# A change to a kernel

A Trainium2 kernel in Tile. Each change is traced through the code before it is run; then its result is given, and at the end why.

## The inputs

From the reference program:

~~~python
D_MODEL = 1024
BATCH = 1
SEQ = 1024
DEPTH = 1
CHUNK = 64
Q_BLOCK = 128
PLE_DIM = 256
GDN_HEADS = 4
GDN_DK = 128
GDN_DV = 128
GDN_CONV = 4
MLA_HEADS = 4
MLA_NOPE = 128
MLA_ROPE = 64
MLA_V = 128
MLA_Q_LORA = 384
MLA_KV_LORA = 256
ROPE_THETA = 10000.0
D_FF = 2816
FFN_CONV = 3
ALPHA = (2.0 * DEPTH) ** 0.25
BETA = (8.0 * DEPTH) ** -0.25
NORM_EPS = 1e-6
GDN_QK = GDN_HEADS * GDN_DK
GDN_VW = GDN_HEADS * GDN_DV
D_IN = 2 * GDN_QK + 2 * GDN_VW + 2 * GDN_HEADS + MLA_Q_LORA + MLA_KV_LORA + MLA_ROPE
D_MIX = GDN_VW + MLA_HEADS * MLA_V
kernel_name = "hybrid_gdn_mla_convffn_deepnorm"
_drawn_inputs = setup_inputs
def setup_inputs(seed: int = 0) -> dict:
    key = jax.random.key(seed)
    ks = jax.random.split(key, 24)
    f32 = jnp.float32
    L = DEPTH
    def nrm(k, shape, scale):
        return jax.random.normal(k, shape, f32) * scale
    dt = jnp.exp(jax.random.uniform(ks[5], (L, GDN_HEADS), f32, math.log(1e-3), math.log(1e-1)))
    return {
        "x": nrm(ks[0], (BATCH, SEQ, D_MODEL), 1.0),
        "p": nrm(ks[1], (L, BATCH, SEQ, PLE_DIM), 1.0),
        "w_in": nrm(ks[2], (L, D_MODEL, D_IN), D_MODEL ** -0.5),
        "gdn_conv_w": nrm(ks[3], (L, GDN_CONV, 2 * GDN_QK + GDN_VW), GDN_CONV ** -0.5),
        "gdn_a_log": jnp.log(jax.random.uniform(ks[4], (L, GDN_HEADS), f32, 1.0, 16.0)),
        "gdn_dt_bias": dt + jnp.log(-jnp.expm1(-dt)),
        "gdn_norm_g": 1.0 + nrm(ks[6], (L, GDN_DV), 0.02),
        "mla_q_norm_g": 1.0 + nrm(ks[7], (L, MLA_Q_LORA), 0.02),
        "mla_w_q_up": nrm(ks[8], (L, MLA_Q_LORA, MLA_HEADS * (MLA_NOPE + MLA_ROPE)), MLA_Q_LORA ** -0.5),
        "mla_kv_norm_g": 1.0 + nrm(ks[9], (L, MLA_KV_LORA), 0.02),
        "mla_w_kv_up": nrm(ks[10], (L, MLA_KV_LORA, MLA_HEADS * (MLA_NOPE + MLA_V)), MLA_KV_LORA ** -0.5),
        "w_out": nrm(ks[11], (L, D_MIX, D_MODEL), BETA * D_MIX ** -0.5),
        "ln1_g": 1.0 + nrm(ks[12], (L, D_MODEL), 0.02),
        "ln1_b": nrm(ks[13], (L, D_MODEL), 0.02),
        "ffn_w_up": nrm(ks[14], (L, D_MODEL, 2 * D_FF), D_MODEL ** -0.5),
        "ffn_conv_w": nrm(ks[15], (L, FFN_CONV, 2 * D_FF), FFN_CONV ** -0.5),
        "ffn_conv_b": nrm(ks[16], (L, 2 * D_FF), 0.01),
        "ffn_w_down": nrm(ks[17], (L, D_FF, D_MODEL), BETA * D_FF ** -0.5),
        "ple_w_gate": nrm(ks[18], (L, D_MODEL, D_MODEL), D_MODEL ** -0.5),
        "ple_b_gate": nrm(ks[19], (L, D_MODEL), 0.01),
        "ple_w_proj": nrm(ks[20], (L, PLE_DIM, D_MODEL), BETA * PLE_DIM ** -0.5),
        "ln2_g": 1.0 + nrm(ks[21], (L, D_MODEL), 0.02),
        "ln2_b": nrm(ks[22], (L, D_MODEL), 0.02),
    }
def setup_inputs(seed=0):
    import zlib
    import numpy as np
    out = dict(_drawn_inputs(seed))
    spreads = {}
    factors = {'gdn_a_log': 2.87,
     'gdn_norm_g': 39.16,
     'mla_q_norm_g': 8.0,
     'mla_kv_norm_g': 8.0,
     'ln1_g': 2.844,
     'ln1_b': 2.722,
     'ffn_conv_b': 8.0,
     'ple_b_gate': 200.0,
     'ln2_g': 20.707,
     'ln2_b': 21.331}
    for name, (base, spread) in spreads.items():
        noise = np.random.default_rng([zlib.crc32(name.encode()), seed]).standard_normal(out[name].shape)
        drawn = base * np.exp(spread * noise) if base else spread * noise
        out[name] = __import__('jax').numpy.asarray(drawn.astype(out[name].dtype))
    for name, factor in factors.items():
        out[name] = (out[name] * factor).astype(out[name].dtype)
    return out
~~~

## The kernel

This version passes the check below. Parts that the changes do not touch are left out, as marked.

~~~python
import heapq
from contextlib import ExitStack
import numpy as np
import concourse.bass as bass
import concourse.tile as tile
from concourse import mybir
from concourse._compat import with_exitstack
F32 = mybir.dt.float32
F32R = mybir.dt.float32r
I32 = mybir.dt.int32
AF = mybir.ActivationFunctionType
ALU = mybir.AluOpType
AX = mybir.AxisListType
P = 128
SEQ = 1024
D = 1024
NH = 4
NTB = SEQ // P
NKT = D // P
D_FF = 2816
NFT = D_FF // P
O_Z = 1536
O_A = 2048
O_CQ = 2056
O_CKV = 2440
O_KR = 2696
ALPHA = 2.0 ** 0.25
# ... lines 28 to 36 stand in the diff
    utri = (i[:, None] <= i[None, :]).astype(np.float32)
    trist = (i[:, None] > i[None, :]).astype(np.float32)
    mask = np.where(i[None, :] <= i[:, None], 0.0, -BIG).astype(np.float32)
    ones = np.ones((P, P), np.float32)
    mats = np.concatenate([ident, utri, trist, ones, mask], axis=1)
    inv = (10000.0 ** (-np.arange(0, 64, 2, dtype=np.float64) / 64.0)).astype(np.float32)
    ang = np.arange(SEQ, dtype=np.float32)[None, :] * inv[:, None]
    cos = np.cos(ang.astype(np.float64)).astype(np.float32)
    sin = np.sin(ang.astype(np.float64)).astype(np.float32)
    rope = np.stack([np.tile(cos, (4, 1)), np.tile(sin, (4, 1))])
# ... lines 47 to 54 left out
):
    nc = tc.nc
    xf, pf, of = x[0], p[0, 0], out[0]
    cpool = ctx.enter_context(tc.tile_pool(name="cpool", bufs=1))
    sb = ctx.enter_context(tc.tile_pool(name="sb", bufs=1))
    tiny = ctx.enter_context(tc.tile_pool(name="tiny", bufs=2))
    psum = ctx.enter_context(tc.tile_pool(name="psum", bufs=2, space=bass.MemoryType.PSUM))
    BUFS = {"s": 45, "gt": 16, "gp": 10, "raw": 3, "whi": 3, "wlo": 3}
    def sbuf(tag, shape, name, dt=F32):
        return sb.tile(shape, dt, tag=tag, bufs=BUFS[tag], name=name)
    def S(name, shape=None, dt=F32):
        return sbuf("s", shape or [P, 512], name, dt)
    def SR(name, shape=None):
        return S(name, shape, F32R)
    def H(name, shape=None, dt=F32):
        return sbuf("gt", shape or [P, 512], name, dt)
    def HR(name, shape=None):
        return H(name, shape, F32R)
# ... lines 73 to 77 left out
    def wait(*aps):
        return max(0.0, max(ready.get(key(x[:] if not isinstance(x, bass.AP) else x), 0.0) for x in aps) - clock[0])
# ... lines 80 to 82 left out
    def hop():
        t, _, gen = heapq.heappop(events)
# ... lines 85 to 102 left out
    def book(engine, cost, delay, outs, ins):
        near = delay if engine == "pe" else 0.0
        at = max([clock[0], busy.get(engine, 0.0)]
                 + [ready.get(k, 0.0) - (near if writer.get(k) is engine else 0.0) for k in outs + ins])
# ... lines 107 to 109 left out
        for k in outs + ins:
            used[k] = max(used.get(k, 0.0), at + cost + delay)
        return at + cost
    class Engine:
        def __init__(self, engine, fixed, rate, pinned=True):
            self.engine, self.fixed, self.rate, self.pinned = engine, fixed, rate, pinned
        def __getattr__(self, name):
            f = getattr(self.engine, name)
            def call(*a, **k):
# ... lines 119 to 121 left out
                aps = [(n, x if isinstance(x, bass.AP) else x[:]) for n, x in list(enumerate(a)) + list(k.items())
                       if isinstance(x, bass.AP) or hasattr(x, "tensor")]
                outs, ins_ = ([key(x) for n, x in aps if (n in (0, "out", "accum_out")) == o] for o in (True, False))
                shape = aps[0][1].shape
                if name == "dma_start":
                    end = book(self.engine, 0.5, 0.0, [], ins_ + outs)
                    busy["dma"] = max(busy.get("dma", 0.0), end + 0.6) + int(np.prod(shape)) / 9e4
                    for x in outs + ins_:
                        used[x] = busy["dma"] + 1.0
                    for x in outs:
                        ready[x] = used[x]
                else:
                    book(self.engine, self.fixed + int(np.prod(shape[1:])) * self.rate, 0.12, outs, ins_)
            return call
    act, dve, sync = Engine(nc.scalar, 0.09, 0.00085), Engine(nc.vector, 0.07, 0.00105), Engine(nc.sync, 0.0, 0.0)
    pool = Engine(nc.gpsimd, 0.15, 0.0019, False)
    def on_pe(ins, cost, o, *ops):
        clock[0] = book("pe", cost, 0.15, [key(o)], [key(x) for x in ops])
        if pins[1]:
            tc.keep_in_program_order(ins)
    def mm(o, a, b, start=True, stop=True):
        n = int(np.prod(b.shape[1:]))
        k = 1.0 if b.dtype == F32R else 4.0
        on_pe(nc.tensor.matmul(o, a, b, start=start, stop=stop), max((k - 1.0) * a.shape[-1] / 1900.0, n * k / 2370.0), o, a, b)
    def tr(o, a, i):
        on_pe(nc.tensor.transpose(o, a, i), 0.107, o, a)
    def bank(tag, shape, name):
        y = psum.tile(shape, F32, tag=tag, name=name)
        k = key(y[:])
        banks[tag].append(k)
        ready[k] = used.get(banks[tag].pop(0), 0.0)
        return y
    def room(*tags):
        return max(0.0, max(used.get(banks[t][0], 0.0) for t in tags) - clock[0])
    def A(name):
        return bank("A", [P, 1024], name)
    def B(name, shape=None):
        return bank("B", shape or [P, 512], name)
    def G(name, shape=None):
        return bank("G", shape or [P, 512], name)
    def T(name, n, dt=F32):
        return tiny.tile([P, n], dt, tag=name, name=name, bufs=1 if n >= 32 else 3)
    def f32(ap):
        return ap.bitcast(F32)
    def split(hi, lo, src, sub=None):
        act.copy(hi, src)
        (sub or dve).tensor_tensor(lo, src, f32(hi), op=ALU.subtract)
    def load_w(src, shape, name):
        raw = sbuf("raw", shape, f"{name}_raw")
        if not isinstance(src, (list, tuple)):
            src = [(raw, src)]
        else:
            src = [(f(raw), s) for f, s in src]
        for d, s in src:
            sync.dma_start(out=d, in_=s)
        return raw
    def split_w(src, shape, name, sub=None):
        raw = load_w(src, shape, name)
        hi = sbuf("whi", shape, f"{name}_hi", F32R)
        lo = sbuf("wlo", shape, f"{name}_lo", F32R)
        split(hi, lo, raw, sub)
        return hi, lo
    def prepare(w, src, shape, name, tags=("raw", "whi", "wlo")):
        raw = load_w(src, shape, name)
        yield wait(raw)
        hi = sbuf(tags[1], shape, f"{name}_hi", F32R)
        act.copy(hi, raw)
        yield wait(hi)
        lo = sbuf(tags[2], shape, f"{name}_lo", F32R)
        dve.tensor_tensor(lo, raw, f32(hi), op=ALU.subtract)
        w += [hi, lo]
    def mm3(outs, nk, w_hi, w_lo, r_hi, r_lo, order=((0,), (1,), (2,))):
        parts = (w_hi, r_hi), (w_lo, r_hi), (w_hi, r_lo)
        steps = [(k, *parts[n]) for ns in order for k in range(nk) for n in ns]
        for i, o in enumerate(outs):
            for j, (k, w, r) in enumerate(steps):
                settle(w(k), r(k, i))
                mm(o, w(k), r(k, i), start=j == 0, stop=j == len(steps) - 1)
                go()
    def rsqrt(y, v, n, e=None):
        e = e or dve
        a = T(f"rs_a{n}", n)
        e.tensor_scalar(y.bitcast(I32), v.bitcast(I32), -0.5, float(0x5F3759DF), op0=ALU.mult, op1=ALU.add)
        for _ in range(3):
            e.tensor_tensor(a, v, y, op=ALU.mult)
            e.tensor_tensor(a, a, y, op=ALU.mult)
            e.tensor_scalar(a, a, -0.5, 1.5, op0=ALU.mult, op1=ALU.add)
# ... lines 209 to 212 left out
    def load_x(t):
        y = sbuf("gp", [P, 1024], f"xr{t}")
        sync.dma_start(out=y, in_=xf[t * P:(t + 1) * P])
        xr.append(y)
# ... lines 217 to 239 left out
    w_of = [[] for _ in jobs]
    def prepare_job(j):
        name, cols = jobs[j]
        src, at = [], 0
        for c0, n in cols:
            src.append((lambda raw, at=at, n=n: raw[:, :, at:at + n], w_in_v[:, :, c0:c0 + n]))
            at += n
        yield from prepare(w_of[j], src, [P, NKT, at], name)
# ... lines 248 to 256 left out
    rows1 = S("rows1", [54, P])
# ... lines 258 to 261 left out
    xh = [[None, None] for _ in range(NKT)]
    xl = [[None, None] for _ in range(NKT)]
    def split_x(hf, k, ps):
        xh[k][hf], xl[k][hf] = SR(f"xh{k}{hf}"), SR(f"xl{k}{hf}")
        split(xh[k][hf], xl[k][hf], ps)
    first = [B("xT00"), G("xT01"), B("xT02"), G("xT03"), A("xT04"), A("xT05")]
    pieces = [first[k] if k < 4 else first[4 + k % 2][:, k // 6 * 512:k // 6 * 512 + 512] for k in range(NKT)]
    nc.vector.memset(junk, 0.0)
    for _ in range(8):
        mm(pieces[3][:, 0:P], junk, junk)
    for t in range(4):
        for k in range(NKT):
            tr(pieces[k][:, t * P:(t + 1) * P], xr[t][:, k * P:(k + 1) * P], ident)
    for _ in range(16):
# ... lines 276 to 281 left out
    def second_half():
        yield wait(*xr[4:])
        for k in range(NKT):
            ps = (B, G)[k % 2](f"xT1{k}")
# ... lines 286 to 292 left out
    def vectors():
        yield max(wait(rows1), room("B"))
        pv = B("pv1", [P, 54])
# ... lines 296 to 298 left out
    def run_half(j, ps, hf):
        until(lambda: len(w_of[j]) == 2 and xh[-1][hf] is not None)
        hi, lo = w_of[j]
        m = hi.shape[2]
        mm3([ps[0:m, hf * 512:hf * 512 + 512]], NKT, lambda k: hi[:, ks[k]], lambda k: lo[:, ks[k]],
            lambda k, i: xh[ks[k]][hf], lambda k, i: xl[ks[k]][hf], ((0, 1), (2,)) if j == 0 else ((0,), (1,), (2,)))
    def run_job(j, post):
        ps = A(jobs[j][0])
        for hf in range(2):
# ... lines 308 to 310 left out
        for hf in range(2):
# ... lines 312 to 316 left out
    krr = [S("krr0", [64, 512]), S("krr1", [64, 512])]
    abT = [S("abT0", [8, 512]), S("abT1", [8, 512])]
    done = set()
    def post_rab(hf, ps):
        c = slice(hf * 512, hf * 512 + 512)
        act.copy(abT[hf], ps[64:72, c])
        act.copy(krr[hf], ps[0:64, c])
        if hf == 1:
            spawn(gates())
    def gates():
        yield max(wait(*abT), room("B"))
        abp = B("abp", [P, NTB, 8])
# ... lines 329 to 335 left out
        act.activation(bexp, abp[:, :, 4:8], AF.Exp, scale=-1.0)
        dve.tensor_scalar_add(bexp, bexp, 1.0)
        dve.reciprocal(beta, bexp)
        dve.tensor_tensor(xa, abp[:, :, 0:4], gab[:, None, 0:4].broadcast_to([P, NTB, NH]), op=ALU.add)
# ... lines 340 to 345 left out
        dve.tensor_scalar(tmp32, z2, 2.0 / 15.0, 2.0 / 13.0, op0=ALU.mult, op1=ALU.add)
# ... lines 347 to 350 left out
        dve.scalar_tensor_tensor(tmp32, xa, 0.0, tmp32, op0=ALU.max, op1=ALU.add)
# ... lines 352 to 354 left out
        yield max(wait(g_t), room("B"))
        cum = B("cum", [P, 3, NTB * NH])
        g_flat = g_t.rearrange("p t h -> p (t h)")
        mm(cum[:, 0], utri, g_flat, start=True, stop=True)
        mm(cum[:, 1], trist, g_flat, start=True, stop=True)
        mm(cum[:, 2], ones, g_flat, start=True, stop=True)
        act.activation(gs[:, 2:5].rearrange("p a t h -> p a (t h)"), cum, AF.Exp)
        dve.scalar_tensor_tensor(nbe, beta, -1.0, egc, op0=ALU.mult, op1=ALU.mult)
        done.add("gates")
    kd_d = tc.dram_tile([NTB, P, 512], F32, name="kd_d")
    et_d = tc.dram_tile([NTB, P, 512], F32, name="et_d")
    qv_d = tc.dram_tile([3, NH, P, SEQ], F32, name="qv_d")
    l_d = tc.dram_tile([NTB, NH, P * P], F32, name="l_d")
    tb_d = tc.dram_tile([P, 1024], F32, name="tb_d")
    ub_d = tc.dram_tile([P, 1024], F32, name="ub_d")
# ... lines 370 to 373 left out
    def sumsq(dst, ps):
        for h in range(NH):
            act.activation(junk, ps[:, h * P:(h + 1) * P], AF.Square, accum_out=dst[:, h:h + 1])
    hs = [slice(h * P, (h + 1) * P) for h in range(NH)]
    blk = [(t // 4, slice((t % 4) * P, (t % 4 + 1) * P)) for t in range(NTB)]
    def conv_half(f, y, ps, hf, then):
        taps = [vec1[:, (3 - i) * 12 + f:(3 - i) * 12 + f + 1] for i in range(4)]
        act.activation(y, ps[:, hf * 512:hf * 512 + 512], AF.Identity, scale=taps[0])
        yield wait(y)
        for i in range(1, 4):
            lo_t = i if hf == 0 else 0
            d, s = y[:, lo_t:512], ps[:, hf * 512 + lo_t - i:hf * 512 + 512 - i]
            dve.scalar_tensor_tensor(d, s, taps[i], d, op0=ALU.mult, op1=ALU.add)
# ... lines 387 to 389 left out
        act.activation(y, y, AF.Silu)
# ... lines 391 to 393 left out
    for h in range(NH):
        pair = sbuf("gp", [P, 2, 512], f"kt{h}")
        kt.append([pair[:, 0], pair[:, 1]])
    flat = lambda v: v.rearrange("p t h -> p (t h)")
    def post_k(h):
        def post(hf, ps):
            def then():
                done.add(f"k{h}{hf}")
# ... lines 402 to 404 left out
    l_pairs = [sbuf("gp", [P, 2, 512], f"l{j}") for j in range(NTB // 2)]
    lms = [l_pairs[t // 2][:, t % 2] for t in range(NTB)]
    ees = {}
    def decay(t):
        gg = [HR(f"gg{t}{i}") for i in range(2)]
# ... lines 410 to 413 left out
        tp = (B, G)[t % 2](f"tp{t}")
        mm(tp, identr, maskr.unsqueeze(1).broadcast_to([P, NH, P]), stop=False)
        for i, y in enumerate(gg):
            mm(tp, utrir, y, start=False, stop=i == 1)
# ... lines 418 to 471 left out
    def solve():
# ... lines 473 to 491 left out
        loads = []
# ... lines 493 to 500 left out
        yield wait(*loads)
        for j in range(NTB // 2):
            yield from inverse(j)
    def inverse(j):
# ... lines 505 to 521 left out
        yield max(wait(nw, ti), room("G"))
# ... lines 523 to 531 left out
        yield max(wait(u), room("B"))
# ... lines 533 to 541 left out
        yield max(wait(nw2, ti), room("G"))
# ... lines 543 to 554 left out
    def chunk(t):
        hf, c = blk[t]
# ... lines 557 to 560 left out
        yield max(wait(qc, et), room("B", "G"))
# ... lines 562 to 570 left out
        yield max(wait(ss, vc), room("B"))
# ... lines 572 to 577 left out
    def step(t):
        hf, c = blk[t]
# ... lines 580 to 583 left out
        if state is not None:
            yield max(wait(state, r), room("G"))
# ... lines 586 to 590 left out
        yield max(wait(r), room("G"))
# ... lines 592 to 596 left out
        if t < NTB - 1:
            yield max(wait(vn, kd), room("G"))
# ... lines 599 to 601 left out
            new = H(f"state{t}")
# ... lines 603 to 611 left out
    def chunk_out(t, qc, et, vn, state):
# ... lines 613 to 620 left out
        yield max(wait(o, vn), room("B"))
# ... lines 622 to 637 left out
        yield max(wait(o, zc), room("B"))
# ... lines 639 to 714 left out
    def query_factors():
        yield max(wait(tot["cq", 0], tot["cq", 1]), room("B"))
        token_factors("cq", q_f, 3 * P)
        pool.tensor_scalar(q_f, q_f, SCALE, 0.0, op0=ALU.mult, op1=ALU.add)
    def compress_norm():
        rs = T("c_rs", NTB)
        yield max(wait(tot["ckv", 0], tot["ckv", 1]), room("B"))
        token_factors("ckv", rs, 2 * P)
        yield wait(rs)
        for hf in range(2):
# ... lines 725 to 727 left out
        for hf in range(2):
            yield max(wait(tot["ckv", hf]), room("G"))
# ... lines 730 to 751 left out
        for hf in halves:
# ... lines 753 to 755 left out
        for hf in range(2):
# ... lines 757 to 761 left out
        for hf in range(2):
# ... lines 763 to 774 left out
        for hf in range(2):
# ... lines 776 to 783 left out
        ps = up_ps(f"qr{i}", 3, cqh, cql)
        y = [H(f"qr{i}{hf}") for hf in range(2)]
        for hf in range(2):
            act.copy(y[hf], ps[:, hf * 512:hf * 512 + 512])
        return y
    def rotate_queries(r, hf):
# ... lines 790 to 798 left out
        for i in range(2):
            hi, lo, y = HR(f"qrh{i}{hf}"), HR(f"qrl{i}{hf}"), (m, a)[i]
            yield wait(y)
            act.copy(hi, y)
            yield wait(hi)
            e.tensor_tensor(lo, y, f32(hi), op=ALU.subtract)
            yield wait(lo)
# ... lines 806 to 818 left out
    def prepare_up(name, what, i, tags=("raw", "whi", "wlo")):
        up_w[name] = []
        src, shape = what(i)
        spawn(prepare(up_w[name], src, shape, f"w{name}", tags))
    def ready_w(name):
        until(lambda: len(up_w[name]) == 2)
        return up_w.pop(name)
    def value_pair(h):
        wh, wl = ready_w(f"v{h}")
        values[h // 2] = []
        for t2 in range(NTB // 2):
            ps = (B, G)[t2 % 2](f"v_{h}_{t2}", [P, 2, 256])
            for tt in range(2):
                t = 2 * t2 + tt
                c = slice((t % 4) * P, (t % 4 + 1) * P)
                mm3([ps[:, tt]], 2, lambda k: ckh[k][t // 4][:, c], lambda k: ckl[k][t // 4][:, c],
                    lambda k, i: wh[:, k], lambda k, i: wl[:, k])
            v = sbuf("gp", [P, 2, 2, 256], f"v{h}_{t2}", F32R)
            split(v[:, 0], v[:, 1], ps)
            values[h // 2].append(v)
    def up_ps(name, nk, chi, clo):
        hi, lo = ready_w(name)
        ps = A(name)
        mm3([ps[:, 0:512], ps[:, 512:1024]], nk, lambda k: hi[:, k], lambda k: lo[:, k],
            lambda k, i: chi[k][i], lambda k, i: clo[k][i])
        return ps
    def up(name, nk, chi, clo):
        ps = up_ps(name, nk, chi, clo)
        oh, ol = [], []
        for hf in range(2):
            a, b = SR(f"{name}h{hf}"), SR(f"{name}l{hf}")
            split(a, b, ps[:, hf * 512:hf * 512 + 512])
            oh.append(a)
            ol.append(b)
# ... lines 853 to 856 left out
    ps0, ps1 = A("rab"), A("k0")
    for hf in range(2):
# ... lines 859 to 876 left out
    ps2 = [A("cq1"), A("cq2")]
    for hf in range(2):
# ... lines 879 to 883 left out
        if hf == 0:
            load_rope(S)
# ... lines 886 to 895 left out
    rps.append(query_parts(1))
    for hf in range(2):
# ... lines 898 to 906 left out
    def softmax(h, qb, ps, y):
# ... lines 908 to 910 left out
        dve.tensor_reduce(mx, ps[:, 0:nk], axis=AX.X, op=ALU.max)
# ... lines 912 to 914 left out
        act.activation(y[:, 0:nk], ps[:, 0:nk], AF.Exp, bias=mx, scale=q_f[:, qb:qb + 1], accum_out=sm)
# ... lines 916 to 919 left out
        done.add(f"p{h}{qb}")
    def score(h, qb):
# ... lines 922 to 924 left out
        hf = qb // 4
        ps = A(f"s{h}_{qb}")
        for b in range((nk + 511) // 512):
            n = max(256, min(512, nk - 512 * b))
            o_ = ps[:, b * 512:b * 512 + n]
            mm(o_, qnh[hf][:, qs], knh[b][:, 0:n], stop=False)
            mm(o_, qnh[hf][:, qs], knl[b][:, 0:n], start=False, stop=False)
            mm(o_, qnl[hf][:, qs], knh[b][:, 0:n], start=False, stop=False)
            mm(o_, q_rot[h][hf][:, qs], k_hh[b][:, 0:n], start=False, stop=False)
            mm(o_, q_rot[h][hf][0:64, qs], k_ll[b][:, 0:n], start=False)
            go()
        y = sbuf(("whi", "wlo")[qb % 2], [P, 1024], f"p{h}_{qb}")
        spawn(softmax(h, qb, ps, y))
        prob[h, qb] = y
    def transposed(h, qq, j2):
        pt = (G, B, G)[j2 % 3](f"pt{h}_{qq}_{j2}", [P, 2, 256])
        a, b = HR(f"pth{h}_{qq}_{j2}", [P, 2, 256]), HR(f"ptl{h}_{qq}_{j2}", [P, 2, 256])
        last = j2 == qq
        for i in range(2):
            j = 2 * j2 + (1 - i if last else i)
# ... lines 945 to 947 left out
        w = slice(P if last else 0, 512)
        flat = [y.rearrange("p i q -> p (i q)")[:, w] for y in (a, b, pt)]
        if last:
            nc.gpsimd.memset(f32(a[:, 0, 0:P]), 0.0)
            nc.gpsimd.memset(f32(b[:, 0, 0:P]), 0.0)
        split(*flat)
        pts[h, qq, j2] = a, b
    def attended(h, qq, j2, ov):
        a, b = pts.pop((h, qq, j2))
        v, vs = values[h // 2][j2], slice((h % 2) * P, (h % 2 + 1) * P)
        for i in range(2):
            jj = 1 - i if j2 == qq else i
            for n, (w, r) in enumerate(((0, a), (1, a), (0, b))):
                mm(ov, v[:, w, jj, vs], r[:, i], start=j2 == i == n == 0, stop=j2 == qq and i == 1 and n == 2)
        go()
        if j2 == qq:
            y = H(f"ovs{h}_{qq}", [P, 256])
            act.copy(y, ov)
            sync.dma_start(out=mm_d[h, :, qq // 2, (qq % 2) * 256:(qq % 2) * 256 + 256], in_=y)
    def attend(h, qq):
        until(lambda: f"p{h}{2 * qq + 1}" in done)
        ov = B(f"ov{h}_{qq}", [P, 256])
        left = list(range(min(2, qq + 1)))
# ... lines 971 to 981 left out
    for n in range(len(rounds) + 2):
        a = attend(*rounds[n - 2]) if n >= 2 else iter(())
        next(a, None)
        if n < len(rounds):
            h, qq = rounds[n]
            if qq == 0 and h < NH - 1:
                if h == 1:
                    prepare_up("v2", src_v, 2, ("raw", "gt", "gt"))
                if h > 0:
                    prepare_up(f"kn{h + 1}", src_kn, h + 1, ("raw", "gt", "gt"))
            if qq == 1 and 0 < h < NH - 1:
                prepare_up(f"qn{h + 1}", src_qn, h + 1, ("raw", "gt", "gt"))
# ... lines 994 to 996 left out
        for _ in a:
# ... lines 998 to 1009 left out
    def broadcast_row(name, src, tag):
        y = sbuf(tag, [P, 2, 512], name)
        nc.sync.dma_start(out=y, in_=src.rearrange("o (h c) -> o h c", c=512).partition_broadcast(P).rearrange("p o h c -> p (o h) c"))
        return y
    def split_wide(name, src, tag):
        raw = sbuf("raw", [P, 2, 512], f"{name}_raw")
        nc.sync.dma_start(out=raw, in_=src)
        if tag == "s":
            parts = [(SR(f"{name}h{i}"), SR(f"{name}l{i}")) for i in range(2)]
        else:
            hi, lo = sbuf(tag, [P, 2, 512], f"{name}h", F32R), sbuf(tag, [P, 2, 512], f"{name}l", F32R)
            parts = [(hi[:, i], lo[:, i]) for i in range(2)]
        for i in range(2):
            split(*parts[i], raw[:, i])
        return parts
    def row_stats(st, r, i, width=512):
        dve.bn_stats(st[:, 6 * i:6 * i + 6], r.rearrange("p h c -> p (h c)")[:, i * width:(i + 1) * width])
    def row_factors(st, n, e=None):
        mv, v, rs = T("ln_mv", 2), T("ln_v", 1), T("ln_rs", 1)
        dve.bn_aggr(mv, st[:, 0:6 * n])
        def factor():
            (e or dve).tensor_scalar(v, mv[:, 1:2], EPS, 1.0, op0=ALU.add, op1=ALU.mult)
# ... lines 1032 to 1034 left out
    def layer_norm(r, g, b, e=None):
# ... lines 1036 to 1041 left out
        act.activation(r, r, AF.Identity, scale=rs, bias=nm)
        dve.tensor_mul(r, r, g)
        nc.gpsimd.tensor_tensor(r, r, b, op=ALU.add)
    w_out_v = w_out[0].rearrange("(k p) c -> p k c", p=P)
    wo = [[None, None] for _ in range(NKT)]
    for dh in range(2):
        for k2 in range(NKT // 2):
            res = split_wide(f"wo{dh}{k2}", w_out_v[:, 2 * k2:2 * k2 + 2, dh * 512:dh * 512 + 512], "s")
            for i in range(2):
                wo[2 * k2 + i][dh] = res[i]
    g1, b1 = broadcast_row("g1", ln1_g, "gp"), broadcast_row("b1", ln1_b, "gp")
    hT_h = [[None, None] for _ in range(NKT)]
    hT_l = [[None, None] for _ in range(NKT)]
    acc = []
    def transpose_h(hf, k):
        ps = G(f"hT{hf}{k}")
        for t in range(4):
            tr(ps[:, t * P:(t + 1) * P], acc[hf * 4 + t][:, k // 4, (k % 4) * P:(k % 4 + 1) * P], ident)
        hT_h[k][hf], hT_l[k][hf] = SR(f"hTh{k}{hf}"), SR(f"hTl{k}{hf}")
        split(hT_h[k][hf], hT_l[k][hf], ps)
    pT = [[None, None] for _ in range(2)]
    def transpose_p(hf):
        pr = sbuf("raw", [P, 4, 256], f"pr{hf}")
        nc.sync.dma_start(out=pr, in_=pf[hf * 512:hf * 512 + 512].rearrange("(t p) c -> p t c", p=P))
        for k in range(2):
            ps = G(f"pT{hf}{k}")
            for t in range(4):
                tr(ps[:, t * P:(t + 1) * P], pr[:, t, k * P:(k + 1) * P], ident)
            a, b = HR(f"pTh{hf}{k}"), HR(f"pTl{hf}{k}")
            split(a, b, ps)
            pT[k][hf] = (a, b)
    for t in range(NTB):
        hf, c = t // 4, slice((t % 4) * P, (t % 4 + 1) * P)
        mh, ml = split_w([(lambda raw: raw[:, 0:NH], mix_d[hf, :, :, c]),
                          (lambda raw: raw[:, NH:], mm_d[:, :, hf, c].rearrange("h p c -> p h c"))],
                         [P, NKT, P], f"mix{t}")
        xr = sbuf("raw", [P, 1024], f"xres{t}")
        nc.sync.dma_start(out=xr, in_=xf[t * P:(t + 1) * P])
        rt = sbuf("gp", [P, 2, 512], f"h{t}")
        r = [rt[:, 0], rt[:, 1]]
        for dh in range(2):
            ps = B(f"mixp{t}{dh}")
            mm3([ps], NKT, lambda k: mh[:, k], lambda k: ml[:, k],
                lambda k, i: wo[k][dh][0], lambda k, i: wo[k][dh][1])
            nc.vector.scalar_tensor_tensor(r[dh], xr[:, dh * 512:dh * 512 + 512], ALPHA, ps, op0=ALU.mult, op1=ALU.add)
        layer_norm(rt, g1, b1, nc.gpsimd if t >= 6 else None)
        acc.append(rt)
        if t in (3, 4):
            transpose_p(t - 3)
# ... lines 1091 to 1096 stand in the diff
    for i in range(2):
        nc.sync.dma_start(out=bg[i], in_=ple_b_gate[:, i * 512:i * 512 + 512].partition_broadcast(P).rearrange("p o c -> p (o c)"))
    for cq4 in range(4):
        c0 = cq4 * 256
        dh, cs = c0 // 512, slice(c0 % 512, c0 % 512 + 256)
        wpr, wph, wpl = S(f"wpr{cq4}", [P, 2, 256]), SR(f"wph{cq4}", [P, 2, 256]), SR(f"wpl{cq4}", [P, 2, 256])
        nc.sync.dma_start(out=wpr, in_=w_proj_v[:, :, c0:c0 + 256])
        split(wph, wpl, wpr)
        wg = [split_w(w_gate_v[:, 4 * i:4 * i + 4, c0:c0 + 256], [P, 4, 256], f"wg{cq4}{i}") for i in range(2)]
        for t in range(NTB):
            if cq4 == 0 and t in (0, 3):
                for k in range(6 if t == 0 else 0, NKT):
                    transpose_h(min(t, 1), k)
            c, hf = slice((t % 4) * P, (t % 4 + 1) * P), t // 4
            gp = B(f"gp{cq4}{t}", [P, 256])
            mm3([gp], NKT, lambda k: hT_h[k][hf][:, c], lambda k: hT_l[k][hf][:, c],
                lambda k, i: wg[k // 4][0][:, k % 4], lambda k, i: wg[k // 4][1][:, k % 4])
# ... lines 1114 to 1124 stand in the diff
    for i, srcs in enumerate(((cw_v[0], cw_v[1]), (cw_v[2], cb_v))):
        rows2 = S(f"rows2{i}", [88, P])
        for j, s in enumerate(srcs):
            nc.sync.dma_start(out=rows2[44 * j:44 * j + 44], in_=s)
# ... lines 1129 to 1153 stand in the diff
            for n, (a, b) in enumerate(((0, 0), (1, 0), (0, 1))):
                mm(ps, gT[k][hf][a][:, c], wd[k][dh][b][:, cols], start=k == n == 0, stop=n == 2 and k == len(gT) - 1)
    def down(group, gT, wd):
        for t in range(NTB):
            c, hf = slice((t % 4) * P, (t % 4 + 1) * P), t // 4
            for dh in range(2):
                ps = (B, G)[dh](f"dn{group}_{t}{dh}")
                mm3([ps], len(gT), lambda k: gT[k][hf][0][:, c], lambda k: gT[k][hf][1][:, c],
                    lambda k, i: wd[k][dh][0], lambda k, i: wd[k][dh][1])
                nc.vector.tensor_add(acc[t][:, dh], ps, acc[t][:, dh])
    def down_last(gT, wd, g, b):
        n, first = len(gT), []
        for t in range(2):
            for dh in range(2):
                first.append((B, G)[dh](f"dl{t}{dh}"))
                down_part(first[-1], gT, wd, t, dh, range(n - 1))
        def center(t):
            dve.scalar_tensor_tensor(acc[t], acc[t], means[t], g, op0=ALU.subtract, op1=ALU.mult)
        def finish_row(t):
            if t < NTB - 4:
                dve.scalar_tensor_tensor(acc[t], acc[t], rss[t], b, op0=ALU.mult, op1=ALU.add)
            else:
                act.mul(acc[t], acc[t], rss[t])
                pool.tensor_tensor(acc[t], acc[t], b, op=ALU.add)
            sync.dma_start(out=of[t * P:(t + 1) * P], in_=acc[t].rearrange("p h c -> p (h c)"))
        means, rss = [], []
        for t in range(NTB):
            r, end = acc[t], t == NTB - 1
            st = T("ln_st", 24)
            for q in range(4 if end else 2):
                width = 256 if end else 512
                dh, cols = q * width // 512, slice(q * width % 512, q * width % 512 + width)
                if t < 2:
                    ps = first[2 * t + dh]
                else:
                    ps = (B, G)[q % 2](f"dl{t}{q}", [P, width])
                    down_part(ps, gT, wd, t, dh, range(n - 1), cols)
                down_part(ps, gT, wd, t, dh, [n - 1], cols)
# ... lines 1192 to 1194 left out
                if end or q == 1:
                    for i in [q] if end else range(2):
                        row_stats(st, r, i, width)
            mean, factor = row_factors(st, 4 if end else 2, None if end else pool)
            means.append(mean)
            if end:
                nm = T("ln_nm", 1)
                dve.tensor_scalar_mul(nm, mean, -1.0)
                act.activation(r[:, 1], r[:, 1], AF.Identity, bias=nm)
                pool.tensor_tensor(r[:, 1], r[:, 1], g[:, 1], op=ALU.mult)
            rs = factor()
            rss.append(rs)
            if 0 < t < NTB - 1:
                finish_row(t - 1)
        before = acc[t - 1]
        act.mul(before, before, rss[t - 1])
        pool.tensor_tensor(before[:, 1], before[:, 1], b[:, 1], op=ALU.add)
        dve.scalar_tensor_tensor(r[:, 0], r[:, 0], mean, g[:, 0], op0=ALU.subtract, op1=ALU.mult)
        for dh in range(2):
            dve.scalar_tensor_tensor(r[:, dh], r[:, dh], rs, b[:, dh], op0=ALU.mult, op1=ALU.add)
            (sync, act)[dh].dma_start(out=of[t * P:(t + 1) * P, dh * 512:dh * 512 + 512], in_=r[:, dh])
# ... lines 1216 to 1240 stand in the diff
            down(f, gT, wd)
            gT, wd = [], []
_INS = ["x", "p", "w_in", "gdn_conv_w", "gdn_a_log", "gdn_dt_bias", "gdn_norm_g", "mla_q_norm_g", "mla_w_q_up",
        "mla_kv_norm_g", "mla_w_kv_up", "w_out", "ln1_g", "ln1_b", "ffn_w_up", "ffn_conv_w", "ffn_conv_b",
        "ffn_w_down", "ple_w_gate", "ple_b_gate", "ple_w_proj", "ln2_g", "ln2_b"]
_OUTS = [((1, 1024, 1024), "float32")]
def kernel(**inputs):
    import concourse.bacc as _bacc
    from concourse.bass_utils import run_bass_kernel_spmd as _run
# ... lines 1250 to 1253 left out
    for name, a in given + [("c_mats", mats), ("c_rope", rope)]:
        arrays[f"in_{name}_dram"] = a
        args.append(nc.dram_tensor(f"in_{name}_dram", a.shape, mybir.dt.from_np(a.dtype), kind="ExternalInput").ap())
    for i, (shape, dtype) in enumerate(_OUTS):
        dt = mybir.dt.from_np(np.dtype(dtype))
        args.append(nc.dram_tensor(f"out_{i}_dram", shape, dt, kind="ExternalOutput").ap())
# ... lines 1260 to 1264 left out
~~~

## The check

Each version is built for the chip and then run in the instruction-level simulator with its race detector on. The run must end, and the outputs must be finite and agree with the reference within bounds. A version can fail by a data race, a semaphore race, a deadlock, NaN or inf, wrong values, a read of memory that it has not written, or a refusal by the build. The simulator fills memory that was never written with NaN and refuses most reads of bytes that still belong to an earlier tile. Tile gives a tile its slot at its first write; tiles of one tag take their slots in the order in which the code first writes them, while other ready work may be reordered; a deadlock over slots is found when the kernel is built.

## Change 1, to the kernel above

~~~diff
--- before.py
+++ after.py
@@ -28,9 +28,9 @@
 EPS = 1e-6
 BIG = 2.0 ** 100
 SCALE = 192.0 ** -0.5
-GROUP = 2
-LAG = 2
-LAST = 4
+GROUP = 4
+LOOK = 5
+LAST = 6
 def _constants():
     i = np.arange(P)
     ident = np.eye(P, dtype=np.float32)
@@ -1091,6 +1091,31 @@
         if t in (5, 6):
             for k in range(3):
                 transpose_h(0, 3 * (t - 5) + k)
+    blocks = {n: [] for n in ("T1", "T2", "T3", "T4")}
+    sums = {}
+    def token_sums(k, half):
+        b11, b21, b12, b22 = ((hT_h[i][hf], hT_l[i][hf]) for hf in range(2) for i in (k, k + 4))
+        def combine(name, terms):
+            y = raw_sum(f"{name}_{k}")
+            (first, _), (second, op) = terms[:2]
+            dve.tensor_tensor(y, first, second, op=op)
+            for x, op in terms[2:]:
+                dve.tensor_tensor(y, y, x, op=op)
+            tag = {"T1": "s", "T2": "s" if k < 2 else "gt", "T3": "gt", "T4": "s"}[name]
+            hi, lo = (sbuf(tag, [P, 512], f"{name}{n}{k}", F32R) for n in "hl")
+            split(hi, lo, y)
+            blocks[name].append((hi, lo))
+            return y
+        def raw_sum(name):
+            return sbuf("gp", [P, 512], name)
+        plus, minus = ALU.add, ALU.subtract
+        (h11, l11), (h21, l21), (h12, l12), (h22, l22) = ([f32(x) for x in b] for b in (b11, b21, b12, b22))
+        if half == 0:
+            t1 = combine("T1", [(h12, plus), (h11, minus), (l12, plus), (l11, minus)])
+            sums[k] = combine("T2", [(h22, plus), (t1, minus), (l22, plus)])
+        else:
+            t3 = combine("T3", [(h22, plus), (h12, minus), (l22, plus), (l12, minus)])
+            combine("T4", [(h21, plus), (f32(blocks["T2"][k][0]), minus), (l21, plus), (f32(blocks["T2"][k][1]), minus)])
     w_gate_v = ple_w_gate[0].rearrange("(k p) c -> p k c", p=P)
     w_proj_v = ple_w_proj[0].rearrange("(k p) c -> p k c", p=P)
     bg = [H(f"bg{i}") for i in range(2)]
@@ -1114,11 +1139,13 @@
             pp = G(f"pp{cq4}{t}", [P, 256])
             mm3([pp], 2, lambda k: pT[k][hf][0][:, c], lambda k: pT[k][hf][1][:, c],
                 lambda k, i: wph[:, k], lambda k, i: wpl[:, k])
-            y = S(f"gt{cq4}{t}", [P, 256])
+            y = sbuf("gp", [P, 256], f"gt{cq4}{t}")
             nc.vector.tensor_add(y, gp, bg[dh][:, cs])
             nc.scalar.activation(y, y, AF.Sigmoid)
             nc.vector.tensor_mul(y, pp, y)
             nc.vector.scalar_tensor_tensor(acc[t][:, dh, cs], acc[t][:, dh, cs], ALPHA, y, op0=ALU.mult, op1=ALU.add)
+            if cq4 == 3:
+                token_sums(t // 2, t % 2)
     vec2 = cpool.tile([P, 2 * 88], F32, name="vec2")
     cw_v = ffn_conv_w[0].rearrange("t (f p) -> t f p", p=P)
     cb_v = ffn_conv_b[0].rearrange("(f p) -> f p", p=P)
@@ -1129,25 +1156,85 @@
         pv = B(f"pv2{i}", [P, 88])
         tr(pv, rows2, ident[0:88, 0:88])
         nc.vector.tensor_copy(vec2[:, 88 * i:88 * i + 88], pv)
-    def conv_taps(dst, ps, taps, width):
-        for i in range(1, width):
-            for hf in range(2):
-                lo_t = i if hf == 0 else 0
-                d = dst[hf][:, lo_t:512]
-                s = ps[:, hf * 512 + lo_t - i:hf * 512 + 512 - i]
-                nc.vector.scalar_tensor_tensor(d, s, taps[i], d, op0=ALU.mult, op1=ALU.add)
     w_up_v = ffn_w_up[0].rearrange("(k p) f -> p k f", p=P)
-    def up_tile(f, name):
-        hi, lo = split_w(w_up_v[:, :, f * P:(f + 1) * P], [P, NKT, P], name)
-        ps = A(name)
-        mm3([ps[:, 0:512], ps[:, 512:1024]], NKT, lambda k: hi[:, k], lambda k: lo[:, k],
-            lambda k, i: hT_h[k][i], lambda k, i: hT_l[k][i])
-        y = [S(f"{name}_0"), S(f"{name}_1")]
-        taps = [vec2[:, (2 - i) * 44 + f:(2 - i) * 44 + f + 1] for i in range(3)]
-        for hf in range(2):
-            nc.scalar.activation(y[hf], ps[:, hf * 512:hf * 512 + 512], AF.Identity, scale=taps[0], bias=vec2[:, 132 + f:133 + f])
-        conv_taps(y, ps, taps, 3)
-        return y
+    g_d = [tc.dram_tile([P, 1024], F32, name=f"g{f}_d") for f in range(NFT)]
+    ffn = [{} for _ in range(NFT)]
+    def operand(f, i):
+        d = ffn[f]
+        if i == 0:
+            for half in range(2):
+                raw = sbuf("raw", [P, 2, 4, P], f"wup{f}_{half}")
+                for n in range(2):
+                    c0 = (n * NFT + f) * P
+                    nc.sync.dma_start(out=raw[:, n], in_=w_up_v[:, 4 * half:4 * half + 4, c0:c0 + P])
+                d[half] = raw
+        lo_, hi_ = d[0], d[1]
+        a11, a21, a12, a22 = lo_[:, 0], lo_[:, 1], hi_[:, 0], hi_[:, 1]
+        name = ("P1", "P2", "P5", "P6", "P3", "P7", "P4")[i]
+        if name == "P5":
+            d["s"] = H(f"ws{f}", [P, 4, P])
+            dve.tensor_tensor(d["s"], a21, a22, op=ALU.add)
+        elif name == "P6":
+            dve.tensor_tensor(d["s"], d["s"], a11, op=ALU.subtract)
+        elif name == "P3":
+            dve.tensor_tensor(a12, a12, d["s"], op=ALU.subtract)
+        elif name == "P7":
+            dve.tensor_tensor(a21, a11, a21, op=ALU.subtract)
+        src = {"P1": a11, "P2": a12, "P5": d.get("s"), "P6": d.get("s"), "P3": a12, "P7": a21, "P4": a22}[name]
+        w = sbuf(("whi", "wlo")[(7 * f + i) % 2], [P, 2, 4, P], f"wup{f}{name}", F32R)
+        split(w[:, 0], w[:, 1], src)
+        d[name] = w
+    def product(f, i):
+        d = ffn[f]
+        name, bank_, block = (("P1", "X", "B11"), ("P2", "Y", "B21"), ("P5", "Z", "T1"), ("P6", "X", "T2"), ("P3", "Z", "B22"),
+                              ("P7", "X", "T3"), ("P4", "X", "T4"))[i]
+        if bank_ not in d:
+            d[bank_] = {"X": B, "Y": A, "Z": G}[bank_](f"ff{bank_}{f}")
+        ps, w, first = d[bank_][:, 0:512], d.pop(name), name in ("P1", "P2", "P5")
+        for k in range(4):
+            h, l = blocks[block][k]
+            for n, (a, b) in enumerate(((0, h), (1, h), (0, l))):
+                mm(ps, w[:, a, k], b, start=first and k == n == 0, stop=k == 3 and n == 2)
+    def conv(f, n, hf, y, src, before):
+        j = n * NFT + f
+        taps = [vec2[:, (2 - i) * 44 + j:(2 - i) * 44 + j + 1] for i in range(3)]
+        act.activation(y, src, AF.Identity, scale=taps[0], bias=vec2[:, 132 + j:133 + j])
+        for i in (1, 2):
+            dve.scalar_tensor_tensor(y[:, i:512], src[:, 0:512 - i], taps[i], y[:, i:512], op0=ALU.mult, op1=ALU.add)
+            if hf:
+                dve.scalar_tensor_tensor(y[:, 0:i], before[:, 512 - i:512], taps[i], y[:, 0:i], op0=ALU.mult, op1=ALU.add)
+    def gated(f, hf):
+        y = ffn[f]["u", hf]
+        dve.tensor_mul(y, y, ffn[f]["g"][:, hf])
+        nc.sync.dma_start(out=g_d[f][:, hf * 512:hf * 512 + 512], in_=y)
+    def after(f, i):
+        d = ffn[f]
+        x, y, z = (d[b][:, 0:512] if b in d else None for b in "XYZ")
+        if i == 0:
+            d["C11"] = H(f"c11_{f}")
+            act.copy(d["C11"], x)
+        elif i == 1:
+            dve.tensor_add(d["C11"], y, d["C11"])
+            d["g"] = sbuf("gp", [P, 2, 512], f"gate{f}")
+            conv(f, 0, 0, d["g"][:, 0], d["C11"], None)
+            act.activation(d["g"][:, 0], d["g"][:, 0], AF.Silu)
+        elif i == 2:
+            d["C22"] = H(f"c22_{f}")
+            act.copy(d["C22"], z)
+        elif i == 3:
+            d["C12"] = H(f"c12_{f}")
+            act.copy(d["C12"], x)
+        elif i == 4:
+            dve.tensor_add(d["C12"], z, d["C12"])
+            conv(f, 0, 1, d["g"][:, 1], d["C12"], d["C11"])
+            act.activation(d["g"][:, 1], d["g"][:, 1], AF.Silu)
+        elif i == 5:
+            dve.tensor_add(d["C22"], x, d["C22"])
+        else:
+            for hf, src in ((0, x), (1, d["C22"])):
+                d["u", hf] = H(f"u{f}_{hf}")
+                conv(f, 1, hf, d["u", hf], src, x)
+                gated(f, hf)
     def down_part(ps, gT, wd, t, dh, ks, cols=slice(0, 512)):
         c, hf = slice((t % 4) * P, (t % 4 + 1) * P), t // 4
         for k in ks:
@@ -1216,25 +1303,31 @@
         dve.tensor_add(before[:, 0], before[:, 0], b[:, 0])
         for dh in range(2):
             (sync, act)[dh].dma_start(out=of[(t - 1) * P:t * P, dh * 512:dh * 512 + 512], in_=before[:, dh])
-    g2 = b2 = None
+    for n, (ks_, hf) in {"B11": (range(4), 0), "B21": (range(4, 8), 0), "B22": (range(4, 8), 1)}.items():
+        blocks[n] = [(hT_h[k][hf], hT_l[k][hf]) for k in ks_]
+    steps = [(f, i) for f in range(NFT) for i in range(7)]
+    for n in range(1, NFT):
+        steps[7 * n - 1:7 * n + 1] = steps[7 * n - 1:7 * n + 1][::-1]
+    loads = [(f, i) for f in range(NFT) for i in range(7)]
+    for n in range(LOOK):
+        operand(*loads[n])
+    for n, (f, i) in enumerate(steps):
+        if n + LOOK < len(loads):
+            operand(*loads[n + LOOK])
+        product(f, i)
+        after(f, i)
     gT, wd = [], []
     for f in range(NFT):
-        gate = up_tile(f, f"fg{f}")
-        up_ = up_tile(NFT + f, f"fu{f}")
-        parts = []
+        raw = sbuf("raw", [P, 2, 512], f"g{f}")
+        nc.sync.dma_start(out=raw, in_=g_d[f].rearrange("p (h c) -> p h c", c=512))
+        parts = [(SR(f"gTh{f}_{hf}"), SR(f"gTl{f}_{hf}")) for hf in range(2)]
         for hf in range(2):
-            nc.scalar.activation(gate[hf], gate[hf], AF.Silu)
-            nc.vector.tensor_mul(up_[hf], up_[hf], gate[hf])
-            a, b = HR(f"gTh{f}_{hf}"), HR(f"gTl{f}_{hf}")
-            split(a, b, up_[hf])
-            parts.append((a, b))
+            split(*parts[hf], raw[:, hf])
         gT.append(parts)
         src = ffn_w_down[0][f * P:(f + 1) * P, :].rearrange("p (h c) -> p h c", c=512)
-        wd.append(split_wide(f"wd{f}", src, "gp" if f == NFT - LAST else "s"))
-        last = f == NFT - 1
-        if last:
+        wd.append(split_wide(f"wd{f}", src, "s"))
+        if f == NFT - 1:
             g2, b2 = broadcast_row("g2", ln2_g, "raw"), broadcast_row("b2", ln2_b, "raw")
-        if last:
             pins[0] = True
             down_last(gT, wd, g2, b2)
         elif f < NFT - LAST and len(gT) == GROUP:
~~~

### Trace

1. Hunks in order.
 - Constants: `GROUP` 2→4, `LAG` dropped, `LOOK = 5`, `LAST` 4→6.
 - `token_sums`: raw sums in tag "gp"; split T1, T4 and T2 (k<2) in "s"; T2 (k≥2) and T3 in "gt".
 - Gate loop: `y` moves from "s" to "gp"; `token_sums(t // 2, t % 2)` runs at `cq4 == 3`.
 - `conv_taps` and `up_tile` go; `g_d` DRAM tiles, `operand`, `product`, `conv`, `gated` and `after` arrive, using "raw", "whi", "wlo", "gt", "gp" and PSUM B, A, G.
 - Tail: blocks B11, B21, B22, the `steps` reorder, the product loop; then gated tiles are reloaded into "s" (`SR`), and all `wd` go in "s".

2. Is the algebra right? `for hf in range(2) for i in (k, k + 4)` gives b11, b21, b12, b22 in that order. T1 = B12−B11, T2 = B22−T1, T3 = B22−B12, T4 = B21−T2. Weights: P5 uses A21+A22, P6 that minus A11, P3 A12 minus the latter, P7 A11−A21. Bank X gathers P1, +P6, +P7, +P4; Z gathers P5, +P3; Y holds P2. C11 = P1+P2, C12 = P1+P6+P5+P3, C22 = P5+(P1+P6+P7), C21 = X at the end. This is the seven-product scheme with correct signs.

3. Do partial reads of X break accumulation? `first=name in ("P1", "P2", "P5")` puts `start` only on the first product of each bank, and each bank holds one group. The Trainium skill's PSUM page says the last flag has no observable effect and a synchronised read in the middle of a group is allowed. `act.copy(d["C11"], x)` reads through Tile's tracked tile, so it is ordered.

4. Does the swapped order need three B banks? For n=1, `(1,0)` precedes `(0,6)`: X0 and X1 are live, two slots. X2 comes at `(2,0)`, after `(0,6)` has ended X0. B has `bufs=2`; it fits. In-place weight updates: `a12` becomes S4 at i=4, after P2's split at i=1; `a21` changes at i=5, after its use at i=2. Both are in order.

5. The "gp" tag has 10 slots. `rt` takes 8, kept as `acc` to the end; `g1` and `b1` take 2 until the layer norms finish. So the gate loop has 2 slots for `gt…` and the raw sums.

6. The "s" tag has 45 slots (`BUFS = {"s": 45, ...`). Slots are counted by tile, whatever its size. In the gate loop at `cq4 == 3`, the holders are:
 - hT_h and hT_l: 8 × 2 × 2 = 32.
 - `wph` and `wpl`: 2, read by `pp` until t=7. `wpr` ends with its split.
 That is 34, which leaves 11.

7. Are any of the 32 hT tiles free early? hf=0 tiles and (k≥4, hf=1) tiles are in B11, B21 and B22, read by later products. The (k<4, hf=1) tiles are read by `lambda k: hT_h[k][hf][:, c]` for t=4..7, up to gp37. None goes before gp37.

8. Running `token_sums` by hand in tag "s":
 - t=0: T1 2, T2 2 → 38.
 - t=1: T4 2 → 40 (T3 is in "gt").
 - t=2: T1 2, T2 2 → 44.
 - t=3: T4 needs 2. `T4h1` takes number 45; `T4l1` is number 46.
 The T blocks themselves live until the products. So `T4l1` must wait for gp37 or pp37, which end the B12 hT tiles or `wph`/`wpl`.

9. Question: can gp37 run while `T4l1` waits, since other ready work may be reordered? The raw T4_1 tile keeps one "gp" slot until the subtract that writes `T4l1` reads it. gt34 can use the other and leave. Then T1_2 takes it; its split writes `T1h2`, tag "s", whose first write comes after `T4l1`'s. So T1_2 is held too, and T2_2 finds no "gp" slot.

10. gt35 is first written after T2_2 in tag "gp", so it never gets a slot. `nc.vector.tensor_add(y, gp, bg[dh][:, cs])` for t=5 is what reads gp35 out. B has two slots: gp35 and gp36 occupy them, and gp37 needs gp35's release. Thus gp37 waits on gt35, gt35 on T2_2, T2_2 on T4_1 or T1_2, both of them on "s", and "s" on gp37 or pp37. G closes the pp37 side likewise: pp35 is read by the multiply into the same `y`, and pp36 holds the second slot. The circle is closed on every order.

11. Could the hT count be lower from the earlier code? `transpose_h` writes `SR(...)` for both halves and all k, and `SR` is `S(..., F32R)`, tag "s". No such tile is released before t=7 of the last `cq4`. The count stands; any further "s" tile still alive would only add.

12. "gt" in the same loop: `bg` 1 (`bg[0]` is last read at `cq4 == 1`), pT 8, T3 of k=0,1 4 → 13 at t=3. After t=3 the hf=0 pT tiles (4) end. t=4 and t=5 add 4 → 13; t=6 → 15; t=7's T3 follows pp37, which frees the other 4. This tag fits.

13. The tail, briefly. f=16..21 satisfy neither `f < NFT - LAST` nor any other `down`, so six tiles collect. Each has gTh/gTl ×2 halves = 4 in "s", and `split_wide(f"wd{f}", src, "s")` adds 4. That is 6 × 8 = 48 against 45. `down_last` reads all k up to t=7, so nothing early is released: its first four banks need k=5 before they end, and k=5's tiles are numbers 41 to 48. The removed lines had put gT in `HR` ("gt") and one `wd` in "gp". This is a second overcommitment of the same tag.

14. In the middle groups, 4 × 8 = 32 "s" tiles are live, with up to 13 of the next group; those wait for `down` to release earlier ones, and `down` does not depend on them. No circle there.

15. Weighing: the algebra, PSUM use and write-before-read order hold. Two slot circles do not: the 46th "s" tile in the gate loop, met first, and the 48 tiles of the last group. Both hold on every schedule, because first writes of one tag keep code order. The forecast is a slot deadlock found when the kernel is built, before any value is computed.

Verdict before the run: it deadlocks (chance of passing: 4 in 100).

### Result

The version deadlocked.

~~~text
DeadlockException: Deadlock detected!
Tile wup1_1_7730 (needed by I-7731, InstDMACopy from kernel.py::1169) is waiting for a slot of tag 'raw' of pool 'sb' (bufs=3); all of that tag's slots are held by wup0_0_7661, wup0_1_7664, wup1_0_7727.
Tile T4l1_7413 (needed by I-7415, InstTensorTensor from kernel.py::119) is waiting for a slot of tag 's' of pool 'sb' (bufs=45); all of that tag's slots are held by T1h0_7247, T1h1_7352, T1l0_7248, T1l1_7353, T2h0_7254, T2h1_7359, T2l0_7255, T2l1_7360, T4h0_7307, T4h1_7412, T4l0_7308, hTh00_5925, hTh01_6308, hTh10_5934, hTh11_6317, hTh20_5943, hTh21_6326, hTh30_6041, hTh31_6335, hTh40_6050, hTh41_6344, hTh50_6059, hTh51_6353, hTh60_6179, hTh61_6362, hTh70_6188, hTh71_6371, hTl00_5926, hTl01_6309, hTl10_5935, hTl11_6318, hTl20_5944, hTl21_6327, hTl30_6042, hTl31_6336, hTl40_6051, hTl41_6345, hT [cut]
Tile T2_2_7461 (needed by I-7462, InstTensorTensor from kernel.py::119) is waiting for a slot of tag 'gp' of pool 'sb' (bufs=10); all of that tag's slots are held by T1_2_7453, T4_1_7408, h0_5355, h1_5444, h2_5533, h3_5622, h4_5731, h5_5840, h6_5956, h7_6072.
Tile gp37_7573 (needed by I-7574, InstMatmult from kernel.py::145) is waiting for a slot of tag 'B' of pool 'psum' (bufs=2); all of that tag's slots are held by gp35_7468, gp36_7521.
Tile pp37_7598 (needed by I-7599, InstMatmult from kernel.py::145) is waiting for a slot of tag 'G' of pool 'psum' (bufs=2); all of that tag's slots are held by pp35_7493, pp36_7546.
If the tiles on a line above must be live at the same time, raise bufs= for their tag or give some of them another tag.
  line 1353, in kernel: with tile.TileContext(nc) as tc:
~~~

## Trying a fix

Steps 8 to 10 found it: `T4l1` lacks an "s" slot, `T2_2` a "gp" slot, and `gp37` and `pp37` their banks behind `gp35` and `pp35`. Every T2 block belongs in "gt", with the FFN temporaries in "s". Step 13's 48 tiles need mending too.

~~~diff
--- before.py
+++ after.py
@@ -1102,5 +1102,5 @@
             for x, op in terms[2:]:
                 dve.tensor_tensor(y, y, x, op=op)
-            tag = {"T1": "s", "T2": "s" if k < 2 else "gt", "T3": "gt", "T4": "s"}[name]
+            tag = "s" if name in ("T1", "T4") else "gt"
             hi, lo = (sbuf(tag, [P, 512], f"{name}{n}{k}", F32R) for n in "hl")
             split(hi, lo, y)
@@ -1173,5 +1173,5 @@
         name = ("P1", "P2", "P5", "P6", "P3", "P7", "P4")[i]
         if name == "P5":
-            d["s"] = H(f"ws{f}", [P, 4, P])
+            d["s"] = S(f"ws{f}", [P, 4, P])
             dve.tensor_tensor(d["s"], a21, a22, op=ALU.add)
         elif name == "P6":
@@ -1212,5 +1212,5 @@
         x, y, z = (d[b][:, 0:512] if b in d else None for b in "XYZ")
         if i == 0:
-            d["C11"] = H(f"c11_{f}")
+            d["C11"] = S(f"c11_{f}")
             act.copy(d["C11"], x)
         elif i == 1:
@@ -1220,8 +1220,8 @@
             act.activation(d["g"][:, 0], d["g"][:, 0], AF.Silu)
         elif i == 2:
-            d["C22"] = H(f"c22_{f}")
+            d["C22"] = S(f"c22_{f}")
             act.copy(d["C22"], z)
         elif i == 3:
-            d["C12"] = H(f"c12_{f}")
+            d["C12"] = S(f"c12_{f}")
             act.copy(d["C12"], x)
         elif i == 4:
@@ -1233,5 +1233,5 @@
         else:
             for hf, src in ((0, x), (1, d["C22"])):
-                d["u", hf] = H(f"u{f}_{hf}")
+                d["u", hf] = S(f"u{f}_{hf}")
                 conv(f, 1, hf, d["u", hf], src, x)
                 gated(f, hf)
@@ -1326,5 +1326,5 @@
         gT.append(parts)
         src = ffn_w_down[0][f * P:(f + 1) * P, :].rearrange("p (h c) -> p h c", c=512)
-        wd.append(split_wide(f"wd{f}", src, "s"))
+        wd.append(split_wide(f"wd{f}", src, "gp" if f == NFT - LAST else "s"))
         if f == NFT - 1:
             g2, b2 = broadcast_row("g2", ln2_g, "raw"), broadcast_row("b2", ln2_b, "raw")
~~~

Through `T1l2`, "s" now holds 34 + 10 = 44, so `gt35` gets its slot and releases `gp37` and `pp37`; later waits end behind those two. The FFN keeps 40 blocks in "s" and at most 5 temporaries, exactly 45, while T2 and T3 fill all 16 of "gt". The last group holds 44 in "s" and two "gp" slots. Numerical bounds, untested so far, remain the larger risk. Chance of passing: 72 in 100.

The patched version stopped with an error in the simulator.

~~~text
RuntimeError: I-7754: start=False matmul into ffX0_7690 outside an open accumulation group in that PSUM bank (none started, already stopped, or the data belongs to another group): missing start=True?
~~~

### A second try, on top of the first

The first fault is gone: the build found no slot deadlock, and one that it hid shows. `I-7754` is a matmul with `start=False` into `ffX0_7690`. Bank X's first product, P1, ends with `stop=k == 3 and n == 2`, which closes the group; P6 then continues it, because `first` names only P1, P2 and P5. P7, P4 and, in bank Z, P3 repeat the slip. The change's `product` set it off; step 3 looked at the chip only. A repair needs whole groups. Delaying the stop would leave X and Z open while `after` reads them, so each product instead starts and stops its own group. A running sum U in SBUF then replaces X: P1, then plus P6, P7 and P4; P5, kept in C22, is added for C12.

~~~diff
--- before.py
+++ after.py
@@ -1191,9 +1191,9 @@
         if bank_ not in d:
             d[bank_] = {"X": B, "Y": A, "Z": G}[bank_](f"ff{bank_}{f}")
-        ps, w, first = d[bank_][:, 0:512], d.pop(name), name in ("P1", "P2", "P5")
+        ps, w = d[bank_][:, 0:512], d.pop(name)
         for k in range(4):
             h, l = blocks[block][k]
             for n, (a, b) in enumerate(((0, h), (1, h), (0, l))):
-                mm(ps, w[:, a, k], b, start=first and k == n == 0, stop=k == 3 and n == 2)
+                mm(ps, w[:, a, k], b, start=k == n == 0, stop=k == 3 and n == 2)
     def conv(f, n, hf, y, src, before):
         j = n * NFT + f
@@ -1212,8 +1212,9 @@
         x, y, z = (d[b][:, 0:512] if b in d else None for b in "XYZ")
         if i == 0:
+            d["U"] = S(f"us{f}")
+            act.copy(d["U"], x)
+        elif i == 1:
             d["C11"] = S(f"c11_{f}")
-            act.copy(d["C11"], x)
-        elif i == 1:
-            dve.tensor_add(d["C11"], y, d["C11"])
+            dve.tensor_add(d["C11"], y, d["U"])
             d["g"] = sbuf("gp", [P, 2, 512], f"gate{f}")
             conv(f, 0, 0, d["g"][:, 0], d["C11"], None)
@@ -1223,16 +1224,19 @@
             act.copy(d["C22"], z)
         elif i == 3:
+            dve.tensor_add(d["U"], x, d["U"])
+        elif i == 4:
             d["C12"] = S(f"c12_{f}")
-            act.copy(d["C12"], x)
-        elif i == 4:
-            dve.tensor_add(d["C12"], z, d["C12"])
+            dve.tensor_add(d["C12"], z, d["U"])
+            dve.tensor_add(d["C12"], d["C12"], d["C22"])
             conv(f, 0, 1, d["g"][:, 1], d["C12"], d["C11"])
             act.activation(d["g"][:, 1], d["g"][:, 1], AF.Silu)
         elif i == 5:
-            dve.tensor_add(d["C22"], x, d["C22"])
+            dve.tensor_add(d["U"], x, d["U"])
+            dve.tensor_add(d["C22"], d["U"], d["C22"])
         else:
-            for hf, src in ((0, x), (1, d["C22"])):
+            dve.tensor_add(d["U"], x, d["U"])
+            for hf, src in ((0, d["U"]), (1, d["C22"])):
                 d["u", hf] = S(f"u{f}_{hf}")
-                conv(f, 1, hf, d["u", hf], src, x)
+                conv(f, 1, hf, d["u", hf], src, d["U"])
                 gated(f, hf)
     def down_part(ps, gT, wd, t, dh, ks, cols=slice(0, 512)):
~~~

Every product now opens and closes its own group, and each bank is read between groups, so the refusal cannot recur. U adds a tile to "s", but C11 and C12 are now written one step later: U, C11, C22, C12 and the next weight sum make 5, as do U, C22, the next U and both u tiles. With 40 blocks that is 45. The values, never yet compared, are the remaining risk. Chance of passing: 80 in 100.

The patched version passed the check.

The pass confirms that the slot circles and the refused group are gone and that the values agree; the patched version was not run on a chip. The patch cures the fault for the check. It gives up accumulation inside banks X and Z: U needs an "s" tile and extra vector adds. "step 3 looked at the chip only" is false: it also cites Tile's tracking. The first try counts one temporary too many: without U at most 4 must live at once, such as C11, C22, C12 and the next weight sum, so "s" needs 44 there, not 45. "A repair needs whole groups" goes too far: the second try shows whole groups as one cure, not as the only one. No run tested the "gp" weight tile alone.

## Why change 1 failed

First writes within a tag keep code order, as stated with the check, so a waiting tile also holds back the later tiles of its tag. Before the change the gate temporaries sat in "s", away from "gp", and no T blocks existed.

The second fault has its own rule: in the simulator, a matmul with `start=False`, issued as this kernel's `mm` issues it, must fall in a group still open in its bank, and `stop` closes it. `up_tile` had kept each sum in one `mm3` group.

On a chip. The build stops while the instructions are being ordered, so no program exists and nothing reaches a chip.

The trace in hindsight. Steps 6 to 10 decided the first fault, and the message bears out the circle that they close.

Step 13's tail fault was never met by itself. The patched version lacks it: one weight tile of the last group in "gp" leaves 48 − 4 = 44 against 45.

Step 3 tested the start flags and the reads, but not the `stop` at the end of each product, so its "each bank holds one group" is false in the check. What it takes from the Trainium skill's PSUM page concerns the chip; the simulator counts `stop` as the end of the group. By that page the refused P6 would still have added to P1 on a chip, so the second patch meets the simulator's rule rather than a fault of the chip. So step 15's finding that the PSUM use holds failed in the check, after the deadlock had hidden it. Step 2's signs stand: the patched version keeps them, and its values passed.

To carry over. When a change puts new long-lived tiles into a tag, count the live tiles at each first write in code order, and ask whether the reader that frees a slot is itself queued behind the waiting tile through another tag or PSUM bank. Where products share a bank, check each start and each stop against the group that the next matmul continues.
